# A change to a kernel

A Trainium2 kernel in raw Bass. Each change is traced through the code before it is run; then its result is given, and at the end why.

## The inputs

From the reference program:

~~~python
D_MODEL = 2048
BATCH = 1
SEQ = 256
DEPTH = 1
DEC_BATCH = 8
DEC_SEQ = 8
PAST_LEN = 1024
PAGE_SIZE = 128
ATT_HEADS = 8
HEAD_DIM = 128
ATT_W = ATT_HEADS * HEAD_DIM
SSM_W = D_MODEL - ATT_W
SSM_GROUP = 16
SSM_GROUPS = SSM_W // SSM_GROUP
SSM_STATE = 64
D_FF = 5632
CONV_W = 3
Q_BLOCK = 128
N_MOD = 6
IN_COLS = 3 * ATT_W + SSM_W + 2 * D_MODEL
DN_ALPHA = (2.0 * DEPTH) ** 0.25
DN_BETA = (8.0 * DEPTH) ** -0.25
LN_EPS = 1e-5
SB_BIAS_LO = -7.0
SB_BIAS_HI = -5.0
kernel_name = 'stick_breaking_s5_hybrid_step'
~~~

The reference program's inputs, by name, type and shape:

~~~text
x_prompt: float32 [1, 256, 2048]
x_sample: float32 [8, 8, 2048]
cache_k: float32 [1, 80, 128, 8, 128]
cache_v: float32 [1, 80, 128, 8, 128]
state_ssm_re: float32 [1, 8, 64, 64]
state_ssm_im: float32 [1, 8, 64, 64]
state_conv: float32 [1, 8, 2, 11264]
page_table: int32 [8, 8]
c_prompt: float32 [1, 2048]
c_sample: float32 [8, 2048]
w_ada: float32 [1, 2048, 12288]
b_ada: float32 [1, 12288]
w_in: float32 [1, 2048, 8192]
w_att_br: float32 [1, 1024, 2048]
w_ssm_br: float32 [1, 1024, 2048]
w_out: float32 [1, 2048, 2048]
sb_bias: float32 [1, 8]
ssm_a_re: float32 [1, 64, 64]
ssm_a_im: float32 [1, 64, 64]
ssm_log_dt: float32 [1, 64]
ssm_b_re: float32 [1, 64, 64, 16]
ssm_b_im: float32 [1, 64, 64, 16]
ssm_c_re: float32 [1, 64, 16, 64]
ssm_c_im: float32 [1, 64, 16, 64]
ssm_d: float32 [1, 1024]
w_glu: float32 [1, 1024, 1024]
b_glu: float32 [1, 1024]
ln1_g: float32 [1, 2048]
ln1_b: float32 [1, 2048]
w_up: float32 [1, 2048, 11264]
conv_w: float32 [1, 3, 11264]
conv_b: float32 [1, 11264]
w_down: float32 [1, 5632, 2048]
ln2_g: float32 [1, 2048]
ln2_b: float32 [1, 2048]
~~~

## The kernel

This version passes the check below. Parts that the changes do not touch are left out, as marked.

~~~python
import math
import concourse.bass as bass
from concourse import mybir
P = 128
F32 = mybir.dt.float32
F32R = mybir.dt.float32r
I32 = mybir.dt.int32
ALU = mybir.AluOpType
ACT = mybir.ActivationFunctionType
ds = bass.ds
D = 2048
NP = 256
SB, ST = 8, 8
T = NP + SB * ST
HEADS, HD = 8, 128
AW = HEADS * HD
SW = D - AW
GROUPS, GC, GS = 64, 16, 64
FF = 5632
PAGE, PAGES = 128, 8
KD = D // P
KA = AW // P
JF = FF // P
MODS = 6
NC = 1 + SB
CHUNK = 8
CP = NP // CHUNK
CT = CP + SB
GB = P // GC
# ... lines 30 to 32 left out
SCALE = HD ** -0.5
EXT = 2 + NP + SB * (2 + ST)
QUARTERS = [12, 12, 10, 10]
TWO_PI = (6.28125, 0.0019350051879882812, 2.0 * math.pi - 6.28125 - 0.0019350051879882812)
ROUND = 1.5 * 2.0 ** 23
PI_IN = 3.1415925
# ... lines 39 to 49 stand in the diff
    def mark(self, instruction):
        instruction.then_inc(self.sem, 1)
        if self.index is None:
            self.count += 1
# ... lines 54 to 60 stand in the diff
        self.settle()
def hybrid_step(nc, x_prompt, x_sample, cache_k, cache_v, state_ssm_re, state_ssm_im, state_conv, page_table,
                c_prompt, c_sample, w_ada, b_ada, w_in, w_att_br, w_ssm_br, w_out, sb_bias,
# ... lines 64 to 67 left out
    n_phys = cache_k.shape[1]
    S = {}
    def sem(name):
        S[name] = nc.alloc_semaphore(name)
        return S[name]
    base = (nc.sbuf_base + 127) // 128 * 128
    def at(name, shape, offset, dtype=F32):
        return nc.alloc_sbuf_tensor_at(name, shape, dtype, offset=base + offset)
    CH = T * 4
    small, r_x, r_h = 0, 16384, 16384 + KD * CH
    r_ring = r_h + 2 * KD * CH
    r_split = r_ring + RING * KD * P * 4
    r_u = r_split + 4 * KD * P * 4
    r_q, r_k, r_v = r_u + KA * CH, r_u + 2 * KA * CH, r_u + 3 * KA * CH
    r_vtok = r_v + KA * CH
    r_attl = r_vtok + 3 * AW * 4
    r_tail = r_attl + KA * CH
# ... lines 85 to 87 left out
    ident = at("ident", [P, P], small + 5568)
    mean_of = at("mean_of", [P, P], small + 6080)
    later = at("later", [P, P], small + 6592)
    ones = at("ones", [P, P], small + 7104)
    r_small2 = small + 7616
    masks = at("masks", [P, 384], small + 13312)
    lam8 = at("lam8", [P, 3, GROUPS], small + 14848)
    bias_h = at("bias_h", [P, HEADS], small + 15616)
    sign = at("sign", [P, 2], small + 15648)
    pages = at("pages", [1, SB * PAGES], small + 15680, I32)
    mask_new = at("mask_new", [ST, HEADS * ST], small + 15936)
# ... lines 99 to 103 left out
    projT = at("projT", [P, 4 * KA, T], r_u)
# ... lines 105 to 120 left out
    pows = [at(f"pow{n}", [P, GROUPS, CHUNK + 1], r_u + i * 2304) for i, n in enumerate(("R", "I"))]
    revs = [at(f"rev{n}", [P, GROUPS, CHUNK], r_u + 4608 + i * 2048) for i, n in enumerate(("R", "I"))]
    b1, b2, c1, c2 = (at(n, [P, GROUPS, GC], r_split + i * 4096) for i, n in enumerate(("b1", "b2", "c1", "c2")))
    bb1, bb2, bt = (at(n, [P, GROUPS, GC], r_split + (4 + i) * 4096) for i, n in enumerate(("bb1", "bb2", "bt")))
    V, VT, PT, PX, P_, w1s = (at(n, [P, GB, P], r_u + 8704 + i * 4096)
                              for i, n in enumerate(("V", "VT", "PT", "PX", "Pm", "w1s")))
    o_s = at("o_s", [P, P], r_u + 8704 + 6 * 4096)
# ... lines 128 to 134 stand in the diff
    pz, pe_, pS = (at(n, [P, 384], r_split + 25600 + i * 1536) for i, n in enumerate(("pz", "pe_", "pS")))
    kh = at("kh", [P, NP], r_split + 30208)
    vh = at("vh", [P, 2, HD], r_split + 31232)
    knew = at("knew", [P, HEADS, ST], r_split + 32256)
    bias_q = at("bias_q", [P, HQ], r_split + 32512)
    vnew = at("vnew", [ST, AW], r_small2)
    attH, attL = at("attH", [P, KA, T], r_v, F32R), at("attL", [P, KA, T], r_attl, F32R)
# ... lines 142 to 184 left out
    bank = [nc.alloc_psum_tensor(f"bank{i}", [P, 512], F32) for i in range(8)]
# ... lines 186 to 190 left out
    for name in ("c_landed x_landed params_landed ssm_landed pages_landed silu_ready ident_ready consts_ready "
                 "flipped flips_read ada_free ada_done act_ada prep_act prep_dve v_ready w_flipped w_read "
                 "w1_stored taps_stored p_stored zeros_stored p_ready mod_ready h_ready hi_done split_done chunk_done own_act "
                 "own_dve own_pool ytk_turned proj_ready u_stored v_stored k_stored vtok_read "
                 "head_staged pz_done state_step bias_landed carried w_saved y_saved p_exp_in p_ln p_s p_cs p_arg p_w p_pv att_p knew_staged vnew_landed "
                 "k_flipped kt_dve kt_act scored s_z s_e_in s_ln s_s s_r s_cs s_arg s_w s_pv att_s zn_done "
                 "uraw_landed w1_landed ug_ready w2_ready ug_flipped u_ready g_done g_read h0_landed scanned "
                 "kt_landed pt_landed us_ready y_done y_read y_stored state_stored ytk_landed y_pre y_gelu y_ready "
                 "glu_gate s_ready m_gate m_read merged_ready m_hi m_ready x_pre mean_done centred squared var_done var_ready "
                 "sd_ready rstd_ready normed h2_ready conv_landed halo conv_ev gelu_done f_ready ext_read rows_ready down_ready "
                 "rows_stored y_out angle_ready").split():
# ... lines 202 to 208 stand in the diff
    FFN = OUT + KD
    stages = [("proj", PROJ, KA, [KD] * 4), ("glu", GLU, KA // 4, [KA] * 4), ("merge", MERGE, KD, [KD, KA, KD, KA]),
              ("out", OUT, KD // 4, [KD] * 4)]
    n0, j0 = FFN, 0
    for q, nj in enumerate(QUARTERS):
        stages.append((f"up{q}", n0, nj // 2, [KD] * 4))
        stages.append((f"down{q}", n0 + 2 * nj, KD // 4, [nj] * 4))
# ... lines 216 to 220 left out
    w_in_d = w_in[0].rearrange("(k p) c -> p k c", p=P)
# ... lines 222 to 228 left out
    def alone(eng):
        eng.sem_inc(S["carried"], 1)
# ... lines 231 to 263 left out
        for first, dst in ((0, stage), (3 * KA, vtok), (2 * KA, stage)):
# ... lines 265 to 275 left out
        for first in (0, 4, 8):
# ... lines 277 to 279 left out
        for first in range(0, SB * 2, 4):
            yield ([(conv_raw[:, first + r, :], 2 * JF) for r in range(4)], P, conv_st[:, first:first + 4, :])
    def rows_out_turns():
        for first in range(0, NC * 2, 4):
# ... lines 284 to 295 left out
    with block:
        @block.sync
        def _(sp):
# ... lines 299 to 315 left out
            with sp.Fori(0, 8) as i:
                for cc in range(4):
                    ada_chunk(i * 4 + cc, cc)
            def load(n, s, K, src):
                sp.wait_ge(S["split_done"], n + 1)
                alone(sp)
# ... lines 322 to 353 stand in the diff
            sp.wait_ge(S["w1_stored"], 16 * BATCHES)
            sp.dma_start(h0raw[:, :, 0, :], state_ssm_re[0].rearrange("b g p -> g b p")).then_inc(S["h0_landed"], 16)
# ... lines 356 to 358 left out
            with sp.Fori(0, BATCHES) as i:
# ... lines 360 to 375 left out
            sp.dma_start(ytk[0:SB * ST, 2, :], y_tok[NP:T]).then_inc(S["ytk_landed"], 16)
            sp.wait_ge(S["y_pre"], KA)
# ... lines 378 to 391 left out
            for q, nj in enumerate(QUARTERS):
                n0 = first_of[f"up{q}"]
                with sp.Fori(0, nj // 2) as i:
                    for cc in range(4):
                        column = (j0 + cc // 2) * P + (cc % 2) * FF
# ... lines 397 to 403 left out
            for o, r in ((conv_prompt[0], 0), (conv_sample[0], 2)):
                n = o.shape[0] * 2
                sp.dma_start(o.rearrange("b i (r c) -> r (b i) c", c=P), rows_t[:, r:r + n, :]).then_inc(S["rows_stored"], 16)
            sp.wait_ge(S["flips_read"], 72)
            sp.dma_start(y_prompt[0].rearrange("(t p) d -> p t d", p=P), ytok[:, 0:2, :]).then_inc(S["y_out"], 16)
            sp.dma_start(y_sample.rearrange("b t d -> (b t) d"), ytok[0:SB * ST, 2, :]).then_inc(S["y_out"], 16)
            sp.wait_ge(S["rows_stored"], 32)
            sp.wait_ge(S["y_out"], 32)
        @block.gpsimd
        def _(pool):
            g = nc.gpsimd
            for name in ("w_saved", "y_saved"):
                pool.sem_inc(S[name], 1)
# ... lines 417 to 440 left out
            with pool.Fori(0, BATCHES) as i:
# ... lines 442 to 459 left out
                pool.sem_inc(S["w_saved"], 1)
                own.end(BATCHES)
            f = 4 + 8 + KD
            def store_rows(prompt, sample, src, name):
                pool.dma_start(prompt.rearrange("(t p) c -> p t c", p=P), src[:, 0:2, :]).then_inc(S[name], 16)
                pool.dma_start(sample, src[0:SB * ST, 2, :]).then_inc(S[name], 16)
# ... lines 466 to 468 left out
            store_rows(v_prompt[0, 0].rearrange("t h d -> t (h d)"), v_sample[0].rearrange("b t h d -> (b t) (h d)"), vtok, "v_stored")
            pool.wait_ge(S["flips_read"], f + 18)
            store_rows(k_prompt[0, 0].rearrange("t h d -> t (h d)"), k_sample[0].rearrange("b t h d -> (b t) (h d)"), stage, "k_stored")
            pool.wait_ge(S["chunk_done"], 2 + GLU)
            own.mark(g.memset(sR[:], 0.0))
            own.mark(g.memset(sz[:], 0.0))
            own.mark(g.memset(se[:], 0.0))
            own.step(g.memset(sS[:], 0.0))
            pool.wait_ge(S["bias_landed"], 16)
# ... lines 478 to 500 stand in the diff
                pool.wait_ge(S["ug_flipped"], i + 1)
                alone(pool)
                for gg in range(GB):
                    last = g.tensor_copy(Ug[:, gg, :].rearrange("c (s n) -> c s n", n=GC), Uraw[:, :, gg * GC:(gg + 1) * GC])
                last.then_inc(S["ug_ready"], 1)
            pool.wait_ge(S["scanned"], 1)
            y_chunks = y_tok.rearrange("(c s) d -> c s d", s=CHUNK)
            with pool.Fori(0, BATCHES) as i:
# ... lines 509 to 517 left out
                pool.sem_inc(S["y_saved"], 1)
# ... lines 519 to 553 left out
        def _(pe):
            t = nc.tensor
            turned = [0]
            def turn(turns, ready=None):
                for n, (sources, rows, _) in enumerate(turns):
# ... lines 559 to 563 left out
                    for src, w in sources:
                        k = src.shape[0]
                        last = t.transpose(b[0:rows, c:c + w], src, ident[0:k, 0:k])
                        c += w
                    last.then_inc(S["flipped"], 1)
# ... lines 569 to 575 stand in the diff
            turn(setup_turns(), {0: lambda: pe.wait_ge(S["silu_ready"], 1), 1: lambda: pe.wait_ge(S["params_landed"], 9 * 16),
                                 3: lambda: pe.wait_ge(S["ssm_landed"], 11 * 16), 12: lambda: pe.wait_ge(S["x_landed"], 32)})
            def ada_chunk(m, landed, cc):
                pe.wait_ge(S["act_ada"], m + 1)
                b = bank[2 + cc % 2]
                for half in range(2):
                    s = (2 * cc + half) % ADA_RING
                    pe.wait_ge(ada_landed[s], landed)
                    for k in range(KD // 2):
                        last = t.matmul(b[:, 0:NC], ada_ring[s][:, k, :], cT[:, half * 8 + k, :],
                                        start=(half == 0 and k == 0), stop=(half == 1 and k == KD // 2 - 1))
                    last.then_inc(S["ada_free"], 1)
            with pe.Fori(0, 8) as i:
# ... lines 589 to 594 left out
                for gg in range(GB):
                    last = t.matmul(bank[6][:, gg * GC:(gg + 1) * GC], V[:, gg, :],
                                    c1[:, ds(i * GB + gg, 1), :].rearrange("p o n -> p (o n)"), start=True, stop=True)
                last.then_inc(S["w_flipped"], 1)
            def product(n, cc, K, half_n, high, low):
# ... lines 600 to 603 left out
                for k in range(K):
                    t.matmul(acc, a[:, k, :], high[:, k, :], start=(k == 0), stop=False)
                    t.matmul(acc, a[:, k, :], low[:, k, :], start=False, stop=False)
                    last = t.matmul(acc, b[:, k, :], high[:, k, :], start=False, stop=(k == K - 1))
                last.then_inc(S["chunk_done"], 1)
# ... lines 609 to 611 left out
            with pe.Fori(0, KA) as i:
# ... lines 613 to 617 left out
            for a_ in acc_free:
                pe.wait_ge(a_, GLU // 2 + 1)
# ... lines 620 to 632 stand in the diff
                    pe.wait_ge(S["kt_act"], i * PAGES + (p + 2))
                    if p == 0:
                        pe.wait_ge(S["s_e_in"], i + 1)
                    for h in range(HEADS):
                        a = p * HQ + h * ST
# ... lines 638 to 684 stand in the diff
                alone(pe)
                for gg in range(GB):
                    last = t.transpose(bank[4][:, gg * CT:(gg + 1) * CT], Ug[:, gg, :], ident[0:CT, 0:CT])
                last.then_inc(S["ug_flipped"], 1)
# ... lines 689 to 691 left out
                for b, w in ((5, W1), (6, W2)):
                    for gg in range(GB):
                        last = t.matmul(bank[b][:, gg * CT:(gg + 1) * CT], w[:, gg, :],
                                        U[:, ds(i * GB + gg, 1), :].rearrange("p o c -> p (o c)"), start=True, stop=True)
                last.then_inc(S["g_done"], 1)
# ... lines 697 to 702 left out
            with pe.Fori(0, BATCHES) as i:
# ... lines 704 to 707 left out
                for gg in range(GB):
                    o = bank[4 + gg // 4][0:CT, (gg % 4) * P:(gg % 4 + 1) * P]
                    t.matmul(o.rearrange("c (s n) -> c s n", n=GC), Us[:, gg, :], Kt[:, :, gg * GC:(gg + 1) * GC], start=True, stop=False)
                    last = t.matmul(o, Hs[:, gg, :], Pt[:, gg, :], start=False, stop=True)
                last.then_inc(S["y_done"], 1)
            pe.wait_ge(S["y_read"], BATCHES + 1)
            pe.wait_ge(S["ytk_landed"], 32)
            for c in range(KA):
                if c >= 4:
                    pe.wait_ge(S["y_pre"], c - 3)
                for tt in range(3):
                    rows = min(P, T - tt * P)
                    last = t.transpose(bank[4 + c % 4][:, tt * P:tt * P + rows], ytk[0:rows, tt, c * P:(c + 1) * P], ident[0:rows, 0:rows])
                last.then_inc(S["ytk_turned"], 1)
            pe.wait_ge(S["y_ready"], KA)
            passes(pe, "glu", None, 0, lambda i, _: [products(i, GLU, cc, KA, ygH, ygL) for cc in range(4)])
            pe.wait_ge(S["s_ready"], KA)
# ... lines 725 to 728 left out
            def layer_norm(nth):
# ... lines 730 to 732 left out
                last.then_inc(S["mean_done"], 1)
# ... lines 734 to 736 left out
                last.then_inc(S["var_done"], 1)
# ... lines 738 to 755 left out
        def _(act):
# ... lines 757 to 760 left out
            act.sem_inc(S["kt_act"], 1)
            act.sem_inc(S["y_read"], 1)
            for s in acc_free:
                act.sem_inc(s, 1)
            act.dma_start(xrows[:, 0:2, :], x_prompt[0].rearrange("(t p) d -> p t d", p=P)).then_inc(S["x_landed"], 16)
            act.dma_start(xrows[0:SB * ST, 2, :], x_sample.rearrange("b t d -> (b t) d")).then_inc(S["x_landed"], 16)
# ... lines 767 to 774 left out
            act.dma_start(log_dt[:], ssm_log_dt.to_broadcast([P, GROUPS])).then_inc(S["ssm_landed"], 16)
            act.dma_start(bias_h[:], sb_bias.to_broadcast([P, HEADS])).then_inc(S["bias_landed"], 16)
            act.wait_ge(S["angle_ready"], 1)
            a.activation(small64[:, 6, :], small64[:, 4, :], ACT.Sin).then_inc(S["prep_act"], 1)
            a.activation(small64[:, 7, :], small64[:, 4, :], ACT.Sin, scale=0.5).then_inc(S["prep_act"], 1)
            def ada_out(m, cc, credit=2):
                act.wait_ge(S["ada_free"], m * 2 + (ADA_RING + 2))
                a.activation(mod[:, ds(m, 1), :].rearrange("p o c -> p (o c)"), bank[2 + cc % 2][:, 0:NC], ACT.Identity,
                             bias=par[:, ds(m, 1)]).then_inc(S["act_ada"], 1)
# ... lines 784 to 811 left out
            def proj_pass(i, next_ks):
                for cc in range(4):
                    for e in range(2):
                        c2_ = 2 * cc + e
                        if e == 0:
                            wait_product(i, PROJ, cc)
                            a.activation(projT[:, ds(i * 4 + cc, 1), :].rearrange("p o t -> p (o t)"),
                                         bank[cc % 2][:, 0:T], ACT.Copy).then_inc(acc_free[cc % 2], 1)
                            split_ahead(i, PROJ, cc, next_ks, [KD] * 4)
                        ada_out(i * 8 + (2 * KD + c2_), c2_)
            act.wait_ge(S["w1_stored"], 16 * BATCHES)
            act.wait_ge(S["taps_stored"], 16 * BATCHES)
            with act.Fori(0, KA - 1) as i:
# ... lines 825 to 853 stand in the diff
            with act.Fori(0, BATCHES) as i:
                act.wait_ge(S["y_done"], i + 2)
                act.wait_ge(S["y_saved"], i + 1)
                for half in range(2):
                    for g4 in range(4):
                        last = a.activation(Yt[:, :, half * 4 + g4, :],
                                            bank[4 + half][0:CT, g4 * P:(g4 + 1) * P].rearrange("c (s n) -> c s n", n=GC), ACT.Copy)
                last.then_inc(S["y_read"], 1)
# ... lines 862 to 867 left out
            def glu_pass(i, next_ks):
                for cc in range(4):
# ... lines 870 to 873 left out
                    a.activation(gate[cc % 2][:], bank[cc % 2][:, 0:T], ACT.Sigmoid,
                                 bias=par[:, P + 120 + m:P + 121 + m]).then_inc(acc_free[cc % 2], 1)
# ... lines 876 to 885 left out
            act.wait_ge(S["s_ready"], KA)
# ... lines 887 to 896 left out
            for q, nj in enumerate(QUARTERS):
                n0 = first_of[f"up{q}"]
                def up_pass(i, next_ks, n0=n0, conv=conv, q=q):
                    for cc in range(4):
# ... lines 901 to 903 left out
                        a.activation(ext[cc][:, 2:2 + NP], b[:, 0:NP], ACT.Copy).then_inc(S["conv_ev"], 1)
                        tail = ext[cc][:, NP + 2:EXT].rearrange("p (b t) -> p b t", b=SB)
                        a.activation(tail[:, :, 2:2 + ST], samples(b), ACT.Copy).then_inc(acc_free[cc % 2], 1)
# ... lines 907 to 917 left out
        def _(dve):
# ... lines 919 to 924 left out
            MUL, ADD, SUB = ALU.mult, ALU.add, ALU.subtract
# ... lines 926 to 965 left out
            v.tensor_scalar(ang, ang, PI_IN, -PI_IN, ALU.min, ALU.max).then_inc(S["angle_ready"], 1)
# ... lines 967 to 1015 left out
            v.tensor_tensor(bb2[:], bb2[:], bt[:], SUB).then_inc(S["prep_dve"], 1)
# ... lines 1017 to 1031 left out
            def modulate(k, shift, scale, high, low, ready, tmp):
# ... lines 1033 to 1036 left out
                v.tensor_tensor(low[:, k, :], tmp, high[:, k, :].bitcast(F32), SUB).then_inc(ready, 1)
# ... lines 1038 to 1056 left out
            def proj_pass(i, next_ks):
                for cc in range(4):
                    split_ahead(i, PROJ, cc, next_ks, [KD] * 4)
# ... lines 1060 to 1067 left out
            read_turns(turns[0:12])
            dve.wait_ge(S["u_stored"], 32)
            read_turns(turns[12:])
# ... lines 1071 to 1122 stand in the diff
                own.mark(v.tensor_scalar(W2[:, :, 0:GS], W1[:, :, GS:P], -1.0, None, MUL))
                v.tensor_copy(W2[:, :, GS:P], W1[:, :, 0:GS]).then_inc(S["w2_ready"], 1)
                dve.wait_ge(S["g_done"], i + 2)
                own.mark(v.tensor_copy(G[:, 0, ds(i * GB, GB), :], bank[5][:, 0:GB * CT].rearrange("p (g c) -> p g c", g=GB)))
                v.tensor_copy(G[:, 1, ds(i * GB, GB), :], bank[6][:, 0:GB * CT].rearrange("p (g c) -> p g c", g=GB)).then_inc(S["g_read"], 1)
                own.end(BATCHES)
# ... lines 1129 to 1134 left out
            with dve.Fori(0, CP) as c:
# ... lines 1136 to 1138 left out
                for half in range(2):
                    own.mark(v.tensor_tensor(t1[:, half, :], state(0, half), l_re, MUL))
                    ins = v.tensor_tensor(t2[:, half, :], state(0, 1 - half), l_neg if half else l_im, MUL)
# ... lines 1142 to 1156 left out
            for c in range(KA):
# ... lines 1158 to 1162 left out
                if c >= 1:
                    dve.wait_ge(S["y_gelu"], c)
                    own.step(v.tensor_copy(ygH[:, c - 1, :], ygl[(c - 1) % 2][:]))
                    v.tensor_tensor(ygL[:, c - 1, :], ygl[(c - 1) % 2][:], ygH[:, c - 1, :].bitcast(F32), SUB).then_inc(S["y_ready"], 1)
# ... lines 1167 to 1169 left out
            v.tensor_tensor(ygL[:, c - 1, :], ygl[(c - 1) % 2][:], ygH[:, c - 1, :].bitcast(F32), SUB).then_inc(S["y_ready"], 1)
            start_stream(GLU, ks_of["glu"])
            for m in range(KA):
                i, cc = m // 4, m % 4
                dve.wait_ge(S["y_ready"], KA)
# ... lines 1175 to 1179 left out
                v.tensor_tensor(sL[:, m, :], part[0][:], sH[:, m, :].bitcast(F32), SUB).then_inc(S["s_ready"], 1)
# ... lines 1181 to 1298 left out
def kernel(**inputs):
# ... lines 1300 to 1304 left out
    for name in _INS:
        a = np.ascontiguousarray(inputs[name])
        arrays[f"in_{name}"] = a
        args.append(nc.dram_tensor(f"in_{name}", a.shape, mybir.dt.from_np(a.dtype), kind="ExternalInput").ap())
    for i, shape in enumerate(_OUTS):
        args.append(nc.dram_tensor(f"out_{i}", shape, F32, kind="ExternalOutput").ap())
# ... lines 1311 to 1313 left out
~~~

## The check

Each version is built for the chip and then run in the instruction-level simulator with its race detector on. The run must end, and the outputs must be finite and agree with the reference within bounds. A version can fail by a data race, a semaphore race, a deadlock, NaN or inf, wrong values, a read of memory that it has not written, or a refusal by the build. The simulator fills memory that was never written with NaN and refuses most reads of bytes that still belong to an earlier tile.

## Change 1, to the kernel above

~~~diff
--- before.py
+++ after.py
@@ -39,11 +39,12 @@
 LOG_2 = (0.693359375, math.log(2.0) - 0.693359375)
 RING = 4
 ADA_RING = 4
+KSLOTS = 4
 class Own:
     def __init__(self, eng, sem):
         self.eng, self.sem, self.count, self.index = eng, sem, 0, None
-    def begin(self, index, per_pass):
-        self.index, self.per_pass, self.k = index, per_pass, 0
+    def begin(self, index, per_pass, first=0):
+        self.index, self.per_pass, self.k, self.first = index, per_pass, 0, first
     def end(self, passes):
         assert self.k == self.per_pass, (self.k, self.per_pass)
         self.count, self.index = self.count + passes * self.per_pass, None
@@ -54,7 +55,7 @@
         else:
             self.k += 1
     def settle(self):
-        at = self.count if self.index is None else self.index * self.per_pass + (self.count + self.k)
+        at = self.count if self.index is None else self.index * self.per_pass + (self.count - self.first * self.per_pass + self.k)
         self.eng.wait_ge(self.sem, at)
     def step(self, instruction):
         self.mark(instruction)
@@ -128,7 +129,7 @@
     vtok = at("vtok", [P, 3, AW], r_vtok)
     stage = at("stage", [P, 3, AW], r_attl)
     vpage = [at(f"vpage{i}", [P, AW], r_ring + i * 4096) for i in range(PAGES)]
-    kpage = [at(f"kpage{i}", [P, AW], r_split + i * 4096) for i in range(2)]
+    kpage = [at(f"kpage{i}", [P, AW], o) for i, o in enumerate((r_split, r_split + 4096, r_tail, r_vtok + 2 * AW * 4))]
     kTp = [at(f"kTp{i}", [P, HEADS, PAGE], r_split + 8192 + i * 4096) for i in range(2)]
     HQ = HEADS * ST
     sz, se, sS, sR = (at(n, [P, PAGES + 1, HQ], r_split + 16384 + i * 2304) for i, n in enumerate(("sz", "se", "sS", "sR")))
@@ -202,7 +203,7 @@
         sem(name)
     ring_landed = [sem(f"ring_landed{i}") for i in range(RING)]
     ada_landed = [sem(f"ada_landed{i}") for i in range(ADA_RING)]
-    kpage_landed = [sem(f"kpage_landed{i}") for i in range(2)]
+    kpage_landed = [sem(f"kpage_landed{i}") for i in range(KSLOTS)]
     vpage_landed = [sem(f"vpage_landed{i}") for i in range(PAGES)]
     acc_free = [sem(f"acc_free{i}") for i in range(2)]
     PROJ, GLU, MERGE, OUT = 0, 4 * KA, 5 * KA, 5 * KA + 4 * KD
@@ -322,32 +323,50 @@
                 sp.dma_start(ring[s][:, 0:K, :], src).then_inc(ring_landed[s], 16)
             sp.wait_ge(S["flipped"], 4 + 8 + KD)
             sp.wait_ge(S["zeros_stored"], 16)
-            def proj_pass(i, column):
+            def proj_load(i, cc, column):
+                load(i * 4 + cc, cc, KD, w_in_d[:, :, ds(column + cc * P, P)])
+            def proj_pass(i, column, next_column):
                 for cc in range(4):
-                    load(i * 4 + cc, cc, KD, w_in_d[:, :, ds(column + cc * P, P)])
+                    if cc == 0:
+                        proj_load(i, 3, column)
+                    elif next_column is not None:
+                        proj_load(i + 1, cc - 1, next_column)
                     for a in range(2):
                         ada_chunk(i * 8 + 2 * KD + 2 * cc + a, 2 * cc + a)
-            with sp.Fori(0, 2) as i:
-                proj_pass(i, i * (4 * P) + 3 * AW)
-            with sp.Fori(2, 8) as i:
-                proj_pass(i, i * (4 * P) - 2 * 4 * P)
+            for cc in range(3):
+                proj_load(0, cc, 3 * AW)
+            proj_pass(0, 3 * AW, 3 * AW + 4 * P)
+            proj_pass(1, 3 * AW + 4 * P, 0)
+            with sp.Fori(2, 7) as i:
+                proj_pass(i, i * (4 * P) - 2 * 4 * P, i * (4 * P) - 4 * P)
+            proj_pass(7, 5 * 4 * P, None)
             sp.dma_start(pages[:], page_table.rearrange("b n -> (b n)").unsqueeze(0)).then_inc(S["pages_landed"], 16)
             sp.wait_ge(S["pages_landed"], 16)
             sp.wait_ge(S["chunk_done"], 2 + GLU)
             sp.wait_ge(S["v_stored"], 32)
+            sp.wait_ge(S["k_stored"], 32)
             ck = cache_k[0].rearrange("n t h d -> n t (h d)")
             cv = cache_v[0].rearrange("n t h d -> n t (h d)")
             vs = v_sample[0].rearrange("b t h d -> b t (h d)")
-            with sp.Fori(0, SB) as i:
-                ids = []
+            def page(i, p):
+                return ds(sp.value_load(pages[0:1, ds(i * PAGES + p, 1)], min_val=0, max_val=n_phys - 1), 1)
+            def attend(i, front=True, back=True):
+                j = i - 1
                 for p in range(PAGES):
-                    ids.append(sp.value_load(pages[0:1, ds(i * PAGES + p, 1)], min_val=0, max_val=n_phys - 1))
-                    sp.wait_ge(S["k_flipped"], i * PAGES + p + 1)
-                    sp.dma_start(kpage[p % 2][:], ck[ds(ids[p], 1)].rearrange("n t c -> (n t) c")).then_inc(kpage_landed[p % 2], 16)
-                sp.wait_ge(S["s_pv"], i + 1)
-                sp.dma_start(vnew[:], vs[ds(i, 1)].rearrange("b t c -> (b t) c")).then_inc(S["vnew_landed"], 16)
-                for p in range(PAGES):
-                    sp.dma_start(vpage[p][:], cv[ds(ids[p], 1)].rearrange("n t c -> (n t) c")).then_inc(vpage_landed[p], 16)
+                    if front:
+                        here = page(i, p)
+                        sp.wait_ge(S["k_flipped"], i * PAGES + p + 1)
+                        sp.dma_start(kpage[p % KSLOTS][:], ck[here].rearrange("n t c -> (n t) c")).then_inc(kpage_landed[p % KSLOTS], 16)
+                    if back and p == PAGES // 2 - 1:
+                        sp.wait_ge(S["s_pv"], j + 1)
+                        sp.dma_start(vnew[:], vs[ds(j, 1)].rearrange("b t c -> (b t) c")).then_inc(S["vnew_landed"], 16)
+                    if back and p >= PAGES // 2:
+                        for n in (2 * p - PAGES, 2 * p - PAGES + 1):
+                            sp.dma_start(vpage[n][:], cv[page(j, n)].rearrange("n t c -> (n t) c")).then_inc(vpage_landed[n], 16)
+            attend(0, back=False)
+            with sp.Fori(1, SB) as i:
+                attend(i)
+            attend(SB, front=False)
             sp.wait_ge(S["s_pv"], SB + 1)
             sp.wait_ge(S["att_p"], HEADS + 1)
             sp.wait_ge(S["u_stored"], 32)
@@ -478,23 +497,31 @@
             for q in range(ST):
                 last = g.tensor_copy(bias_q[:].rearrange("p (h q) -> p h q", q=ST)[:, :, q], bias_h[:])
             own.step(last)
-            with pool.Fori(0, SB) as i:
-                own.begin(i, 7)
-                pool.wait_ge(S["p_pv"], i + 1)
-                own.step(g.tensor_copy(kh[:].unsqueeze(1), projT[:, ds(i + 2 * KA, 1), 0:NP]))
-                g.tensor_copy(vh[:], vtok[:, 0:2, ds(i * HD, HD)]).then_inc(S["head_staged"], 1)
-                pool.wait_ge(S["zn_done"], i + 1)
-                g.tensor_copy(knew[:], projT[:, 2 * KA:3 * KA, ds(i * ST + NP, ST)]).then_inc(S["knew_staged"], 1)
-                pool.wait_ge(S["s_s"], i + 1)
-                alone(pool)
-                own.step(g.tensor_copy(sR[:, PAGES - 2, :], sS[:, PAGES - 1, :]))
-                for p in range(PAGES - 3, -1, -1):
-                    ins = g.tensor_tensor(sR[:, p, :], sR[:, p + 1, :], sS[:, p + 1, :], ALU.add)
-                    if p:
-                        own.step(ins)
-                    else:
-                        ins.then_inc(S["s_r"], 1)
-                own.end(SB)
+            def attend(i, front=True, back=True):
+                j = i - 1
+                if back:
+                    pool.wait_ge(S["p_pv"], j + 1)
+                    own.step(g.tensor_copy(kh[:].unsqueeze(1), projT[:, ds(j + 2 * KA, 1), 0:NP]))
+                    g.tensor_copy(vh[:], vtok[:, 0:2, ds(j * HD, HD)]).then_inc(S["head_staged"], 1)
+                if front:
+                    pool.wait_ge(S["zn_done"], i + 1)
+                    g.tensor_copy(knew[:], projT[:, 2 * KA:3 * KA, ds(i * ST + NP, ST)]).then_inc(S["knew_staged"], 1)
+                if back:
+                    pool.wait_ge(S["s_s"], j + 1)
+                    alone(pool)
+                    own.step(g.tensor_copy(sR[:, PAGES - 2, :], sS[:, PAGES - 1, :]))
+                    for p in range(PAGES - 3, -1, -1):
+                        ins = g.tensor_tensor(sR[:, p, :], sR[:, p + 1, :], sS[:, p + 1, :], ALU.add)
+                        if p:
+                            own.step(ins)
+                        else:
+                            ins.then_inc(S["s_r"], 1)
+            attend(0, back=False)
+            with pool.Fori(1, SB) as i:
+                own.begin(i, 7, first=1)
+                attend(i)
+                own.end(SB - 1)
+            attend(SB, front=False)
             pool.wait_ge(S["s_pv"], SB + 1)
             with pool.Fori(0, BATCHES) as i:
                 pool.wait_ge(S["uraw_landed"], i * 16 + 16)
@@ -569,7 +596,7 @@
                     turned[0] += 1
             pe.sem_inc(S["ada_free"], ADA_RING)
             pe.sem_inc(S["chunk_done"], 2)
-            pe.sem_inc(S["k_flipped"], 2)
+            pe.sem_inc(S["k_flipped"], KSLOTS)
             for name in ("scored", "g_done", "y_done", "ug_flipped", "p_pv", "zn_done", "s_pv", "w_flipped"):
                 pe.sem_inc(S[name], 2 if name == "scored" else 1)
             pe.wait_ge(S["ident_ready"], 1)
@@ -620,13 +647,14 @@
             turn(proj_turns())
             pe.wait_ge(S["consts_ready"], 1)
             pe.wait_ge(S["flips_read"], turned[0])
-            with pe.Fori(0, SB) as i:
+            def attend(i, front=True, back=True):
+                j = i - 1
                 def flip(p):
-                    pe.wait_ge(kpage_landed[p % 2], i * 64 + 16 * (p // 2 + 1))
+                    pe.wait_ge(kpage_landed[p % KSLOTS], i * (16 * PAGES // KSLOTS) + 16 * (p // KSLOTS + 1))
                     pe.wait_ge(S["kt_dve"], i * PAGES + (p + 1))
                     pe.wait_ge(S["kt_act"], i * PAGES + (p + 1))
                     for h in range(HEADS):
-                        last = t.transpose(bank[h // 4][:, (h % 4) * P:(h % 4 + 1) * P], kpage[p % 2][:, h * HD:(h + 1) * HD], ident[:])
+                        last = t.transpose(bank[h // 4][:, (h % 4) * P:(h % 4 + 1) * P], kpage[p % KSLOTS][:, h * HD:(h + 1) * HD], ident[:])
                     last.then_inc(S["k_flipped"], 1)
                 def score(p):
                     pe.wait_ge(S["kt_dve"], i * PAGES + (p + 2))
@@ -638,47 +666,60 @@
                         last = t.matmul(bank[2][:, a:a + ST], kTp[p % 2][:, h, :],
                                         projT[:, KA + h, ds(i * ST + NP, ST)], start=True, stop=True)
                     last.then_inc(S["scored"], 1)
-                flip(0)
-                pe.wait_ge(S["head_staged"], i + 1)
-                pe.wait_ge(S["att_p"], i + 1)
-                q = projT[:, ds(i + KA, 1), :].rearrange("p o t -> p (o t)")
-                t.matmul(bank[4][:, 0:NP], kh[:, 0:P], q[:, 0:NP], start=True, stop=True)
-                t.matmul(bank[4][:, NP:NP + P], kh[:, P:NP], q[:, P:NP], start=True, stop=True).then_inc(S["pz_done"], 1)
-                for p in range(1, PAGES):
-                    flip(p)
-                    score(p - 1)
-                    if p == 3:
-                        pe.wait_ge(S["p_s"], i + 1)
-                        t.matmul(bank[5][:, 0:384], later[:], pS[:], start=True, stop=False)
-                        t.matmul(bank[5][:, P:NP], ones[:], pS[:, NP:NP + P], start=False, stop=True).then_inc(S["p_cs"], 1)
-                    if p == 6:
-                        pe.wait_ge(S["p_w"], i + 1)
-                        t.matmul(bank[4][:, 0:NP], vh[:, 0, :], pe_[:, 0:NP], start=True, stop=False)
-                        t.matmul(bank[4][:, P:NP], vh[:, 1, :], pe_[:, NP:NP + P], start=False, stop=True).then_inc(S["p_pv"], 1)
-                score(PAGES - 1)
-                pe.wait_ge(S["knew_staged"], i + 1)
-                alone(pe)
-                for h in range(HEADS):
-                    last = t.matmul(bank[7][0:ST, h * ST:(h + 1) * ST], knew[:, h, :],
-                                    projT[:, KA + h, ds(i * ST + NP, ST)], start=True, stop=True)
-                last.then_inc(S["zn_done"], 1)
-                pe.wait_ge(S["s_s"], i + 1)
-                t.matmul(bank[3][:], later[:], sS[:, 0:PAGES, :].rearrange("p a c -> p (a c)"), start=True, stop=False)
-                t.matmul(bank[3][:], ones[0:ST, :], sS[0:ST, PAGES:PAGES + 1, :].to_broadcast([ST, PAGES, HQ]), start=False, stop=False)
-                t.matmul(bank[7][0:ST, HQ:2 * HQ], later[0:ST, 0:ST], sS[0:ST, PAGES, :], start=True, stop=True)
-                pe.wait_ge(S["s_r"], i + 1)
-                t.matmul(bank[3][:], ones[:], sR[:, 0:PAGES, :].rearrange("p a c -> p (a c)"), start=False, stop=True).then_inc(S["s_cs"], 1)
-                pe.wait_ge(S["s_w"], i + 1)
-                pe.wait_ge(S["att_s"], i + 1)
-                pe.wait_ge(S["vnew_landed"], i * 16 + 16)
+                def head_scores():
+                    pe.wait_ge(S["head_staged"], j + 1)
+                    pe.wait_ge(S["att_p"], j + 1)
+                    q = projT[:, ds(j + KA, 1), :].rearrange("p o t -> p (o t)")
+                    t.matmul(bank[4][:, 0:NP], kh[:, 0:P], q[:, 0:NP], start=True, stop=True)
+                    t.matmul(bank[4][:, NP:NP + P], kh[:, P:NP], q[:, P:NP], start=True, stop=True).then_inc(S["pz_done"], 1)
+                def sums():
+                    pe.wait_ge(S["p_s"], j + 1)
+                    t.matmul(bank[5][:, 0:384], later[:], pS[:], start=True, stop=False)
+                    t.matmul(bank[5][:, P:NP], ones[:], pS[:, NP:NP + P], start=False, stop=True).then_inc(S["p_cs"], 1)
+                    pe.wait_ge(S["s_s"], j + 1)
+                    t.matmul(bank[3][:], later[:], sS[:, 0:PAGES, :].rearrange("p a c -> p (a c)"), start=True, stop=False)
+                    t.matmul(bank[3][:], ones[0:ST, :], sS[0:ST, PAGES:PAGES + 1, :].to_broadcast([ST, PAGES, HQ]), start=False, stop=False)
+                    t.matmul(bank[7][0:ST, HQ:2 * HQ], later[0:ST, 0:ST], sS[0:ST, PAGES, :], start=True, stop=True)
+                    pe.wait_ge(S["s_r"], j + 1)
+                    t.matmul(bank[3][:], ones[:], sR[:, 0:PAGES, :].rearrange("p a c -> p (a c)"), start=False, stop=True).then_inc(S["s_cs"], 1)
+                def outputs():
+                    pe.wait_ge(S["p_w"], j + 1)
+                    t.matmul(bank[4][:, 0:NP], vh[:, 0, :], pe_[:, 0:NP], start=True, stop=False)
+                    t.matmul(bank[4][:, P:NP], vh[:, 1, :], pe_[:, NP:NP + P], start=False, stop=True).then_inc(S["p_pv"], 1)
+                    pe.wait_ge(S["s_w"], j + 1)
+                    pe.wait_ge(S["att_s"], j + 1)
+                    pe.wait_ge(S["vnew_landed"], j * 16 + 16)
+                    for p in range(PAGES):
+                        pe.wait_ge(vpage_landed[p], j * 16 + 16)
+                    for h in range(HEADS):
+                        o = bank[6][:, h * ST:(h + 1) * ST]
+                        for p in range(PAGES):
+                            t.matmul(o, vpage[p][:, h * HD:(h + 1) * HD], se[:, p, h * ST:(h + 1) * ST], start=(p == 0), stop=False)
+                        last = t.matmul(o, vnew[:, h * HD:(h + 1) * HD], se[0:ST, PAGES, h * ST:(h + 1) * ST], start=False, stop=True)
+                    last.then_inc(S["s_pv"], 1)
                 for p in range(PAGES):
-                    pe.wait_ge(vpage_landed[p], i * 16 + 16)
-                for h in range(HEADS):
-                    o = bank[6][:, h * ST:(h + 1) * ST]
-                    for p in range(PAGES):
-                        t.matmul(o, vpage[p][:, h * HD:(h + 1) * HD], se[:, p, h * ST:(h + 1) * ST], start=(p == 0), stop=False)
-                    last = t.matmul(o, vnew[:, h * HD:(h + 1) * HD], se[0:ST, PAGES, h * ST:(h + 1) * ST], start=False, stop=True)
-                last.then_inc(S["s_pv"], 1)
+                    if front:
+                        flip(p)
+                    if back and p == 0:
+                        head_scores()
+                    if front and p:
+                        score(p - 1)
+                    if back and p == 4:
+                        sums()
+                    if back and p == 7:
+                        outputs()
+                if front:
+                    score(PAGES - 1)
+                    pe.wait_ge(S["knew_staged"], i + 1)
+                    alone(pe)
+                    for h in range(HEADS):
+                        last = t.matmul(bank[7][0:ST, h * ST:(h + 1) * ST], knew[:, h, :],
+                                        projT[:, KA + h, ds(i * ST + NP, ST)], start=True, stop=True)
+                    last.then_inc(S["zn_done"], 1)
+            attend(0, back=False)
+            with pe.Fori(1, SB) as i:
+                attend(i)
+            attend(SB, front=False)
             pe.wait_ge(S["att_s"], SB + 1)
             with pe.Fori(0, BATCHES) as i:
                 pe.wait_ge(S["ug_ready"], i + 1)
@@ -825,29 +866,33 @@
                 proj_pass(i, [KD] * 4)
             proj_pass(KA - 1, None)
             act.wait_ge(S["flips_read"], 4 + 8 + KD + 18)
-            with act.Fori(0, SB) as i:
+            def attend(i, front=True, back=True):
+                j = i - 1
                 def read_page(p):
-                    act.wait_ge(S["k_flipped"], i * PAGES + (p + 3))
+                    act.wait_ge(S["k_flipped"], i * PAGES + (p + KSLOTS + 1))
                     act.wait_ge(S["scored"], i * PAGES + (p + 1))
                     a.activation(kTp[p % 2][:, 4:8, :].rearrange("p h k -> p (h k)"), bank[1][:], ACT.Copy).then_inc(S["kt_act"], 1)
-                read_page(0)
-                read_page(1)
-                act.wait_ge(S["p_exp_in"], i + 1)
-                own.begin(i, 2)
-                own.step(a.activation(pe_[:], pe_[:], ACT.Exp))
-                a.activation(pe_[:], pe_[:], ACT.Ln, bias=1.0).then_inc(S["p_ln"], 1)
-                for p in (2, 3, 4):
-                    read_page(p)
-                act.wait_ge(S["p_arg"], i + 1)
-                a.activation(pe_[:], pe_[:], ACT.Exp).then_inc(S["p_w"], 1)
-                for p in (5, 6, 7):
-                    read_page(p)
-                act.wait_ge(S["s_e_in"], i + 2)
-                own.step(a.activation(se[:], se[:], ACT.Exp))
-                a.activation(se[:], se[:], ACT.Ln, bias=1.0).then_inc(S["s_ln"], 1)
-                act.wait_ge(S["s_arg"], i + 1)
-                a.activation(se[:], se[:], ACT.Exp).then_inc(S["s_w"], 1)
-                own.end(SB)
+                for p in range(PAGES):
+                    if front:
+                        read_page(p)
+                    if back and p == 1:
+                        act.wait_ge(S["s_e_in"], j + 2)
+                        own.mark(a.activation(se[:], se[:], ACT.Exp))
+                        act.wait_ge(S["p_exp_in"], j + 1)
+                        own.step(a.activation(pe_[:], pe_[:], ACT.Exp))
+                        a.activation(pe_[:], pe_[:], ACT.Ln, bias=1.0).then_inc(S["p_ln"], 1)
+                        a.activation(se[:], se[:], ACT.Ln, bias=1.0).then_inc(S["s_ln"], 1)
+                    if back and p == 5:
+                        act.wait_ge(S["p_arg"], j + 1)
+                        a.activation(pe_[:], pe_[:], ACT.Exp).then_inc(S["p_w"], 1)
+                        act.wait_ge(S["s_arg"], j + 1)
+                        a.activation(se[:], se[:], ACT.Exp).then_inc(S["s_w"], 1)
+            attend(0, back=False)
+            with act.Fori(1, SB) as i:
+                own.begin(i, 2, first=1)
+                attend(i)
+                own.end(SB - 1)
+            attend(SB, front=False)
             with act.Fori(0, BATCHES) as i:
                 act.wait_ge(S["ug_flipped"], i + 2)
                 a.activation(U[:, ds(i * GB, GB), :].rearrange("p g c -> p (g c)"), bank[4][:, 0:GB * CT], ACT.Copy).then_inc(S["u_ready"], 1)
@@ -1071,52 +1116,65 @@
             dve.wait_ge(S["k_stored"], 32)
             dve.wait_ge(S["bias_landed"], 16)
             new = sS[0:ST, PAGES, :]
-            with dve.Fori(0, SB) as i:
-                own.begin(i, 10)
+            def attend(i, front=True, back=True):
+                j = i - 1
                 def read_page(p):
-                    dve.wait_ge(S["k_flipped"], i * PAGES + (p + 3))
+                    dve.wait_ge(S["k_flipped"], i * PAGES + (p + KSLOTS + 1))
                     dve.wait_ge(S["scored"], i * PAGES + (p + 1))
                     v.tensor_copy(kTp[p % 2][:, 0:4, :].rearrange("p h k -> p (h k)"), bank[0][:]).then_inc(S["kt_dve"], 1)
-                read_page(0)
-                dve.wait_ge(S["pz_done"], i + 1)
-                own.step(v.tensor_scalar(pz[:], bank[4][:, 0:384], SCALE, bias_h[:, ds(i, 1)], MUL, ADD))
-                v.scalar_tensor_tensor(out=pe_[:], in0=pz[:], scalar=-1.0, in1=pz[:], op0=MUL, op1=ALU.min).then_inc(S["p_exp_in"], 1)
-                read_page(1)
-                read_page(2)
-                dve.wait_ge(S["p_ln"], i + 1)
-                own.step(v.scalar_tensor_tensor(out=pS[:], in0=pz[:], scalar=0.0, in1=pe_[:], op0=ALU.max, op1=ADD))
-                v.scalar_tensor_tensor(out=pS[:], in0=masks[:], scalar=1.0, in1=pS[:], op0=ADD, op1=MUL).then_inc(S["p_s"], 1)
-                read_page(3)
-                read_page(4)
-                dve.wait_ge(S["p_cs"], i + 1)
-                own.step(v.tensor_tensor(pz[:], pz[:], bank[5][:, 0:384], SUB))
-                v.scalar_tensor_tensor(out=pe_[:], in0=masks[:], scalar=1e30, in1=pz[:], op0=MUL, op1=ADD).then_inc(S["p_arg"], 1)
-                for p in (5, 6, 7):
-                    read_page(p)
-                dve.wait_ge(S["p_pv"], i + 2)
-                o = bank[4][:, 0:NP].unsqueeze(1)
-                own.step(v.tensor_copy(attH[:, ds(i, 1), 0:NP], o))
-                v.tensor_tensor(attL[:, ds(i, 1), 0:NP], o, attH[:, ds(i, 1), 0:NP].bitcast(F32), SUB).then_inc(S["att_p"], 1)
-                dve.wait_ge(S["scored"], i * PAGES + (PAGES + 2))
-                own.mark(v.scalar_tensor_tensor(out=sz[:, 0:PAGES, :], in0=bank[2][:].rearrange("p (a c) -> p a c", a=PAGES), scalar=SCALE,
-                                                in1=bias_q[:].unsqueeze(1).to_broadcast([P, PAGES, HQ]), op0=MUL, op1=ADD))
-                dve.wait_ge(S["zn_done"], i + 2)
-                own.step(v.scalar_tensor_tensor(out=sz[0:ST, PAGES, :], in0=bank[7][0:ST, 0:HQ], scalar=SCALE, in1=bias_q[0:ST, :], op0=MUL, op1=ADD))
-                v.scalar_tensor_tensor(out=se[:], in0=sz[:], scalar=-1.0, in1=sz[:], op0=MUL, op1=ALU.min).then_inc(S["s_e_in"], 1)
-                dve.wait_ge(S["s_ln"], i + 1)
-                own.step(v.scalar_tensor_tensor(out=sS[:], in0=sz[:], scalar=0.0, in1=se[:], op0=ALU.max, op1=ADD))
-                v.scalar_tensor_tensor(out=new, in0=mask_new[:], scalar=1.0, in1=new, op0=ADD, op1=MUL).then_inc(S["s_s"], 1)
-                dve.wait_ge(S["s_cs"], i + 1)
-                own.mark(v.tensor_tensor(se[:, 0:PAGES, :], sz[:, 0:PAGES, :], bank[3][:].rearrange("p (a c) -> p a c", a=PAGES), SUB))
-                own.step(v.tensor_tensor(sz[0:ST, PAGES, :], sz[0:ST, PAGES, :], bank[7][0:ST, HQ:2 * HQ], SUB))
-                v.scalar_tensor_tensor(out=se[0:ST, PAGES, :], in0=mask_new[:], scalar=1e30, in1=sz[0:ST, PAGES, :], op0=MUL, op1=ADD)\
-                    .then_inc(S["s_arg"], 1)
-                dve.wait_ge(S["s_pv"], i + 2)
-                o = bank[6][:, 0:HQ].rearrange("p (h q) -> p h q", q=ST)
-                cols = ds(i * ST + NP, ST)
-                own.step(v.tensor_copy(attH[:, :, cols], o))
-                v.tensor_tensor(attL[:, :, cols], o, attH[:, :, cols].bitcast(F32), SUB).then_inc(S["att_s"], 1)
-                own.end(SB)
+                def scores():
+                    dve.wait_ge(S["scored"], j * PAGES + (PAGES + 2))
+                    own.mark(v.scalar_tensor_tensor(out=sz[:, 0:PAGES, :], in0=bank[2][:].rearrange("p (a c) -> p a c", a=PAGES), scalar=SCALE,
+                                                    in1=bias_q[:].unsqueeze(1).to_broadcast([P, PAGES, HQ]), op0=MUL, op1=ADD))
+                    dve.wait_ge(S["zn_done"], j + 2)
+                    own.step(v.scalar_tensor_tensor(out=sz[0:ST, PAGES, :], in0=bank[7][0:ST, 0:HQ], scalar=SCALE, in1=bias_q[0:ST, :], op0=MUL, op1=ADD))
+                    v.scalar_tensor_tensor(out=se[:], in0=sz[:], scalar=-1.0, in1=sz[:], op0=MUL, op1=ALU.min).then_inc(S["s_e_in"], 1)
+                def head_scores():
+                    dve.wait_ge(S["pz_done"], j + 1)
+                    own.step(v.tensor_scalar(pz[:], bank[4][:, 0:384], SCALE, bias_h[:, ds(j, 1)], MUL, ADD))
+                    v.scalar_tensor_tensor(out=pe_[:], in0=pz[:], scalar=-1.0, in1=pz[:], op0=MUL, op1=ALU.min).then_inc(S["p_exp_in"], 1)
+                def softplus():
+                    dve.wait_ge(S["s_ln"], j + 1)
+                    own.mark(v.scalar_tensor_tensor(out=sS[:], in0=sz[:], scalar=0.0, in1=se[:], op0=ALU.max, op1=ADD))
+                    dve.wait_ge(S["p_ln"], j + 1)
+                    own.step(v.scalar_tensor_tensor(out=pS[:], in0=pz[:], scalar=0.0, in1=pe_[:], op0=ALU.max, op1=ADD))
+                    v.scalar_tensor_tensor(out=new, in0=mask_new[:], scalar=1.0, in1=new, op0=ADD, op1=MUL).then_inc(S["s_s"], 1)
+                    v.scalar_tensor_tensor(out=pS[:], in0=masks[:], scalar=1.0, in1=pS[:], op0=ADD, op1=MUL).then_inc(S["p_s"], 1)
+                def log_weights():
+                    dve.wait_ge(S["p_cs"], j + 1)
+                    own.step(v.tensor_tensor(pz[:], pz[:], bank[5][:, 0:384], SUB))
+                    v.scalar_tensor_tensor(out=pe_[:], in0=masks[:], scalar=1e30, in1=pz[:], op0=MUL, op1=ADD).then_inc(S["p_arg"], 1)
+                    dve.wait_ge(S["s_cs"], j + 1)
+                    own.mark(v.tensor_tensor(se[:, 0:PAGES, :], sz[:, 0:PAGES, :], bank[3][:].rearrange("p (a c) -> p a c", a=PAGES), SUB))
+                    own.step(v.tensor_tensor(sz[0:ST, PAGES, :], sz[0:ST, PAGES, :], bank[7][0:ST, HQ:2 * HQ], SUB))
+                    v.scalar_tensor_tensor(out=se[0:ST, PAGES, :], in0=mask_new[:], scalar=1e30, in1=sz[0:ST, PAGES, :], op0=MUL, op1=ADD)\
+                        .then_inc(S["s_arg"], 1)
+                def outputs():
+                    dve.wait_ge(S["p_pv"], j + 2)
+                    o = bank[4][:, 0:NP].unsqueeze(1)
+                    own.step(v.tensor_copy(attH[:, ds(j, 1), 0:NP], o))
+                    v.tensor_tensor(attL[:, ds(j, 1), 0:NP], o, attH[:, ds(j, 1), 0:NP].bitcast(F32), SUB).then_inc(S["att_p"], 1)
+                    dve.wait_ge(S["s_pv"], j + 2)
+                    o = bank[6][:, 0:HQ].rearrange("p (h q) -> p h q", q=ST)
+                    cols = ds(j * ST + NP, ST)
+                    own.step(v.tensor_copy(attH[:, :, cols], o))
+                    v.tensor_tensor(attL[:, :, cols], o, attH[:, :, cols].bitcast(F32), SUB).then_inc(S["att_s"], 1)
+                steps = {0: scores, 3: softplus, 5: log_weights} if back else {}
+                for p in range(PAGES):
+                    if p in steps:
+                        steps[p]()
+                    if front:
+                        read_page(p)
+                    if back and p == 0:
+                        head_scores()
+                if back:
+                    outputs()
+            attend(0, back=False)
+            with dve.Fori(1, SB) as i:
+                own.begin(i, 10, first=1)
+                attend(i)
+                own.end(SB - 1)
+            attend(SB, front=False)
             with dve.Fori(0, BATCHES) as i:
                 dve.wait_ge(S["w1_landed"], i * 16 + 16)
                 own.begin(i, 2)
~~~

### Trace

1. Hunks in order.
- `KSLOTS = 4`; `Own.begin(..., first=0)` and `settle` subtract `first * per_pass`.
- `kpage`: two slots become four, the new ones at `r_tail` and `r_vtok + 2 * AW * 4`; `kpage_landed` has four semaphores.
- SP: projection loads run three chunks ahead with passes 0, 1 and 7 peeled; a `k_stored` wait is added; attention becomes `attend(i, front, back)` with back sequence j = i-1.
- Pool, PE, ACT and DVE: the same skew, peeled at 0 and SB. Banks 0-7, `sz/se/sS/sR`, `pz/pe_/pS`, `kh/vh/knew` and their semaphores are touched. `k_flipped` is primed with 4.

2. Own counts. Loop trip 1 on Pool: `index*7 + (count - 7 + k)` = count + k. Trip 7: count + 42 + k, after six full passes. `end(SB - 1)` adds 49, and the last peel runs with `index` None, so marks raise `count`. Pool marks: kh 1, first sR 1, p = 5..1 five: 7. ACT: mark + step = 2. DVE: scores 2, head_scores 1, softplus 2, log_weights 3, outputs 2: 10. The three asserts in `end` hold.

3. Addresses. CH = 1280. r_h = 36864, r_ring = 77824, r_split = 110592, r_u = 143360, r_v = 174080, r_vtok = 184320, r_attl = 196608, r_tail = 206848. Slot 2 covers 206848-210944; `stage` ends at 208896, 2048 bytes inside it. Slot 3 covers 192512-196608, which is `vtok[:, 2, :]`.
The usable space is about 208 KiB, about 1,900 bytes more than slot 2's end, and the value of `base` is not printed. No refusal can be derived.

4. Do the new slots hit live data? Stage is read by the k store, and the new `sp.wait_ge(S["k_stored"], 32)` precedes the first page load. vtok row block 2 is read by the v store, closed by `v_stored` 32. Pool's `vh` copy takes `vtok[:, 0:2, ...]` only. `attL` is 10240 bytes and ends exactly at 206848. Other tenants of r_tail would stand in left-out lines; none is printed.

5. Projection loads. Does the look-ahead skip or repeat a chunk? Prologue 0, 1, 2; pass 0 loads 3, 4, 5, 6; pass 7 loads 31 only. Columns: pass 1 gets 3584, pass 2 gets 0, trip i hands on `i*512 - 512` = (i+1)*512 - 1024, and pass 7 has 2560. All match the old formulas, and slot `cc - 1` equals chunk mod 4.
Can it lock? `load` waits `split_done` >= n + 1; the priming is not printed, but a four-slot ring implies four credits, so chunk 4i+cc+3 needs the split of chunk 4i+cc-1. That chunk is consumed by the product before ACT reaches the `ada_out` of cc, so SP does not wait on an ada result it has yet to feed.

6. Page ring. Credit 4: load p waits `k_flipped >= i*8+p+1`, meaning flip p-4 is complete. The PE wait is `i*32 + 16*(p//4+1)`: i=0 p=0 is 16, p=7 is 32; i=1 p=0 is 48; i=7 p=7 is 256. Slots get two loads per sequence. Only one load per semaphore is in flight, since the next awaits the flip. Readers wait `p + KSLOTS + 1`, which is 4 credits plus flip p itself.

7. Deadlock walk, trip i=1, j=0.
- DVE starts with `scores()`: `scored >= 10` is two credits plus eight scores from the peel, and `zn_done >= 2` is the peel's zn. `s_e_in` becomes 2.
- PE: flip(0) needs kt 9, delivered by the peel; `head_scores` needs `head_staged` from Pool (`p_pv >= 1`, primed). DVE reads page 0, then waits `pz_done`. PE flip(1), then score(0) with `s_e_in >= 2`, satisfied.
- ACT reads pages 0 and 1, then does both exp/ln pairs. DVE reads 1 and 2, then softplus waits `s_ln` and `p_ln`, both after ACT's page 1. PE flip(3) needs only page 2; flip(4) needs page 3, which DVE reads after softplus.
- PE `sums()` follows flip(4) and score(3): `p_s` and `s_s` come from softplus, `s_r` from Pool, whose earlier wait is `zn_done >= 2`. DVE reads page 4, then `log_weights` waits `p_cs` and `s_cs`.
- ACT reads page 5 (flip(5) is after sums), then waits `p_arg` and `s_arg`, which DVE gives before its own page 5.
- PE `outputs()` at p=7 needs `p_w`, `s_w` and the V pages. SP has already issued them: its last page wait is `k_flipped >= 16`, i.e. flip(3) of this trip. DVE `outputs` follows page 7. score(7) needs page 7, read before DVE's outputs.
No cycle. The final peel has back steps only and runs in the same order.

8. PSUM banks.
- Bank 2: score(0) of i is held by `s_e_in >= i+1`, signalled after DVE read bank 2 and bank 7 for j, because the signalling instruction follows a settle.
- Bank 7: sums writes columns 64-128 after `s_s`; DVE reads them before `s_arg`; zn writes after `outputs`, which waited `s_w`.
- Banks 3 and 5: PE waits `s_s`/`p_s` of j, which follow DVE's reads for j-1 in log_weights, completed before `att_s`-side work through `s_arg`/`p_arg`.
- Bank 4: `att_p >= j+1`. Bank 6: `att_s >= j+1`. Banks 0 and 1: `kt_dve`/`kt_act`.
Every start flag opens a group alone in its bank, so accumulation is unbroken; the Trainium skill says a first matmul clears bits, not data.

9. SBUF reuse. `se` is rewritten by scores(j) after DVE's `s_pv >= j+1` in the previous outputs. `sS` is rewritten after `s_cs` of j-1. `sR`: Pool waits `s_s` of j, hence after `s_cs` of j-1. `pe_` follows `p_pv`. `kh/vh` follow `p_pv >= j+1`. `knew` follows `zn_done >= i+1`. vpage and vnew follow `s_pv >= j+1`.
Same-engine reads after writes, which the skill's DRAIN warning makes unsafe unguarded: softplus marks sS, then steps pS, so the settle covers both before `new`; log_weights marks se and settles through the sz step; ACT's marked Exp(se) is covered by Exp(pe_)'s settle before either Ln.

10. First reads. `sz`, `se` and `bias_q` are written on Pool and settled before `knew_staged`, which leads through zn to DVE's scores. The value loads of page ids rise in number; each is used at once, and no register limit is printed. `page(j, n)` reads the right sequence.

11. Weighing. No certain fault on the printed lines. The riskiest access is the page load into r_tail and vtok's third block, closed by the new `k_stored` wait beside `v_stored`; unseen r_tail tenants and the register count remain. The forecast is that it passes.

Verdict before the run: it passes the check (chance of passing: 79 in 100).

### Result

The version failed with a data race.

~~~text
RaceCondition: Single-core race (core 0)
READ(bias_q_136) without proper synchronization with prior op WRITE(bias_q_136) which is Pool instruction #80, but this READ is only synchronized with Pool instructions through #66.
Prior Instruction I-1997 :  PL TensorCopy wait:S[bias_landed]>=16 out=[dt.float32@bias_q_136_set:[[64, 128], [8, 8]]] in=[dt.float32@bias_h_58_set:[[8, 128], [1, 8]]] 
Current Instruction I-10442 : DVE TensorScalarPtr wait:S[scored]>=R[DVE_tmp_10439] out=[dt.float32@sz_126_set:[[576, 128], [1, 512]]] in=[dt.float32@bank2_set:[[512, 128], [1, 512]], 0.08838834764831845, dt.float32@bias_q_136_set:[[64, 128], [0, 8], [1, 64]]] op0=AluOpType.mult reverse0=False op1=AluOpType.add reverse1=False apply_transpose=False is_tensor_scalar_addr=False is_scalar_tensor_tensor=True is_tensor_tensor_scan=False negate_second_output=False  update:S[own_dve]++1
~~~

## Trying a fix

The message names DVE's first `scores()` instruction. It reads `bias_q` after waiting only for `scored`, while Pool #80, the last of the eight `bias_q` copies, is unordered with it; DVE is synchronized with Pool only through #66. `score(p)` on PE needs no Pool result. Before the change, DVE first passed `pz_done`, which PE raised after `head_staged`, sent by Pool after those copies. The peeled `attend(0, back=False)` has no head work, and `0: scores` precedes `head_scores`. Step 10's chain through `knew_staged` and `zn_done` exists, but DVE waits for `zn_done` only one instruction later. The `sz` write has the same slip against Pool's memset. The repair is an earlier `zn_done` wait, which covers both without a new semaphore; the later `se` and `sS` writes already follow it.

~~~diff
--- before.py
+++ after.py
@@ -1125,7 +1125,7 @@
                 def scores():
                     dve.wait_ge(S["scored"], j * PAGES + (PAGES + 2))
+                    dve.wait_ge(S["zn_done"], j + 2)
                     own.mark(v.scalar_tensor_tensor(out=sz[:, 0:PAGES, :], in0=bank[2][:].rearrange("p (a c) -> p a c", a=PAGES), scalar=SCALE,
                                                     in1=bias_q[:].unsqueeze(1).to_broadcast([P, PAGES, HQ]), op0=MUL, op1=ADD))
-                    dve.wait_ge(S["zn_done"], j + 2)
                     own.step(v.scalar_tensor_tensor(out=sz[0:ST, PAGES, :], in0=bank[7][0:ST, 0:HQ], scalar=SCALE, in1=bias_q[0:ST, :], op0=MUL, op1=ADD))
                     v.scalar_tensor_tensor(out=se[:], in0=sz[:], scalar=-1.0, in1=sz[:], op0=MUL, op1=ALU.min).then_inc(S["s_e_in"], 1)
~~~

Pool settles its memsets and `bias_q` copies before `knew_staged`; PE waits for that before raising `zn_done` to 2, so DVE's first read and `sz` write now follow them. No count changes. The awaited `zn_done` comes from the previous trip or the peel and needs nothing from this `scores()`, so no cycle arises. What remains is a second fault hidden behind this one, likely in left-out tenants of `r_tail`; passing is more probable. Chance of passing: 85 in 100.

The patched version passed the check.

The run confirms that the earlier `zn_done` wait closes the reported race and that no second fault stops the check; the patched version was not run on a chip. It cures the fault. It gives up overlap: each trip's page scores now wait for `zn`, though the setup needs ordering once. "`score(p)` on PE needs no Pool result" is too broad: its pages load after `k_stored`, whose stores Pool issues before the copies. Pool #80 is not "the last of the eight `bias_q` copies" but the first: the message shows it with the `bias_landed` wait and without the increment that `own.step(last)` puts on the last copy. The forecast's `r_tail` worry guessed at left-out lines.

## Why change 1 failed

The rule comes from the architecture page of the Trainium skill: engines run in parallel, so a read needs a semaphore chain from its write. `own.step(last)` makes only Pool wait for its own copies. Before the change, the `head_staged` and `pz_done` waits came before the scores in each trip and carried that order to DVE.

On a chip the read is equally unordered and could take stale bias; the eight page loads probably let Pool finish first (not run).

The trace in hindsight. Step 10 went wrong: "`sz`, `se` and `bias_q` are written on Pool and settled before `knew_staged`, which leads through zn to DVE's scores." It treated `scores()` as one event behind `zn_done`. Step 11's "No certain fault on the printed lines" falls with it. Step 7 had even listed both waits without placing the reads between them. The removed lines, with `pz_done` ahead of the scores, were the hint.

Step 8's "Every start flag opens a group alone in its bank" is also false: per sequence bank 2 takes sixty-four `start=True` matmuls, bank 4 three (two in `head_scores()`, one in `outputs()`), bank 6 eight and bank 7 nine. Each group is complete before the next start in its bank, so nothing was lost. Step 5's four credits were inferred, not read.

To carry over. When a loop is skewed and its first trip peeled, list the cross-engine waits that the peel drops or that now come later, and for each one-time setup write trace a semaphore chain to the first instruction on each other engine that reads or overwrites it, placing each wait before or after that instruction.
